# A change to a kernel

A Trainium2 kernel in Tile. Each change is traced through the code before it is run; then its result is given, and at the end why.

## The inputs

From the reference program:

~~~python
D_MODEL = 1024
BATCH = 1
SEQ = 128
DEPTH = 2
DEC_BATCH = 1
DEC_SEQ = 512
PAST_LEN = 128
GRID_W = 64
Q_BLOCK = 128
HEAD_DIM = 64
GA_HEADS = 8
GA_KV_HEADS = 2
NA_HEADS = 8
NA_WIN_ROWS = 8
NA_WIN_COLS = 16
SSM_WIDTH = 512
SSM_GROUP_CH = 16
SSM_GROUPS = SSM_WIDTH // SSM_GROUP_CH
SSM_STATE = 64
D_FF = 2816
N_BRANCH = 3
ROPE_THETA = 10000.0
EPS = 1e-6
STEP_MIN = 1e-3
STEP_MAX = 1e-1
GA_Q_W = GA_HEADS * HEAD_DIM
GA_KV_W = GA_KV_HEADS * HEAD_DIM
NA_W = NA_HEADS * HEAD_DIM
IN_SPLITS = (GA_Q_W, GA_KV_W, GA_KV_W, SSM_WIDTH, NA_W, NA_W, NA_W, N_BRANCH * D_MODEL)
IN_WIDTH = GA_Q_W + 2 * GA_KV_W + SSM_WIDTH + 3 * NA_W + N_BRANCH * D_MODEL
kernel_name = 'hybrid_flow_trunk_step'
~~~

The reference program's inputs, by name, type and shape:

~~~text
x_prompt: float32 [1, 128, 1024]
x_sample: float32 [1, 512, 1024]
c: float32 [1, 1024]
cache_ga_k: float32 [1, 2, 128, 2, 64]
cache_ga_v: float32 [1, 2, 128, 2, 64]
cache_na_k: float32 [1, 2, 128, 8, 64]
cache_na_v: float32 [1, 2, 128, 8, 64]
state_ssm_re: float32 [1, 2, 2, 32, 64]
state_ssm_im: float32 [1, 2, 2, 32, 64]
c_ctx: float32 [1024]
w_mod: float32 [2, 1024, 6144]
b_mod: float32 [2, 6144]
norm_g: float32 [2, 4, 1024]
w_in: float32 [2, 1024, 5888]
qk_norm_g: float32 [2, 2, 64]
na_rpb: float32 [2, 8, 15, 31]
ssm_lam_re: float32 [2, 2, 32, 64]
ssm_lam_im: float32 [2, 2, 32, 64]
ssm_log_step: float32 [2, 2, 32]
ssm_b_re: float32 [2, 2, 32, 64, 16]
ssm_b_im: float32 [2, 2, 32, 64, 16]
ssm_c_re: float32 [2, 2, 32, 16, 64]
ssm_c_im: float32 [2, 2, 32, 16, 64]
ssm_d: float32 [2, 512]
w_glu: float32 [2, 512, 512]
w_br_a: float32 [2, 512, 1024]
w_br_b: float32 [2, 512, 1024]
w_br_c: float32 [2, 512, 1024]
w_out: float32 [2, 1024, 1024]
w_up: float32 [2, 1024, 5632]
conv_w: float32 [2, 3, 5632]
conv_b: float32 [2, 5632]
w_down: float32 [2, 2816, 1024]
~~~

## The kernel

This version passes the check below. Parts that the changes do not touch are left out, as marked.

~~~python
from contextlib import ExitStack
import numpy as np
import concourse.bass as bass
import concourse.tile as tile
from concourse import mybir
from concourse.masks import make_identity
F = mybir.dt.float32
R = mybir.dt.float32r
I32 = mybir.dt.int32
ALU = mybir.AluOpType
AF = mybir.ActivationFunctionType
AX = mybir.AxisListType
NL = 2
D = 1024
NT = 640
HA = 384
EPS = 1e-6
NFF = 22
CP = 643
MAGIC = 12582912.0
INV_2PI = 0.15915494309189535
PI_C1 = 6.28125
PI_C2 = 0.0019350051879882812
PI_C3 = 3.019916050561733e-07
HALF_PI = 1.5707963267948966
PI_MAX = 3.1415925
RSQ_C = float(2.0 ** -64.5 / 2.0886)
HALVES = ((0, HA), (HA, NT - HA))
B_LRE, B_LIM, B_LST, B_H0, B_SD, B_CW, B_CB, B_BM, B_NG, NBLOB = (
    0, 64, 128, 192, 256, 260, 392, 436, 484, 516)
AHEAD = (14, 12)
EARLY = (4, 2)
HALF_U = (0, 4)
HALF_UP = 5
KEEP = {8: 7, NFF: 3}
GROUPS = {8: ((0, 1), (2,), (3, 4)), NFF: ((0, 1, 2), (3, 4))}
ORDER = {8: (range(8), range(1, 8), (1, 2, 7, 6, 5, 4, 3, 0)), NFF: (range(NFF), range(NFF - 1, -1, -1))}
NCH = NL * (134 + sum(k - n for k, n in KEEP.items()))
class Trunk:
    def __init__(self, tc, A, O):
        self.tc, self.nc, self.A, self.O = tc, tc.nc, A, O
        self.held, self.place = {}, {}
        self.keys, self.kept = [], {}
    def top(self):
        return self.tc.high_priority()
    def run_all(self, gen):
        for _ in gen:
            pass
    def weave(self, gen, bg, rate):
        due = 0.0
        for _ in gen:
            due += rate
            while due >= 1.0:
                next(bg, None)
                due -= 1.0
            yield
        yield from bg
    def ps(self):
        self.n_ps += 1
        if self.n_ps % 3 == 0 and not self.apart:
            return self.m1()
        return self.p_mm.tile([128, 512], F, tag="mm", name="mm", bufs=2)
    def m1(self):
        return self.p_m1.tile([128, 512], F, tag="m1", name="m1")
    def tq(self):
        return self.p_tq.tile([128, 512], F, tag="tq", name="tq")
    def px(self):
        return self.p_mx.tile([128, 512], F, tag="mx", name="mx")
    def tp(self, name="tp"):
        return self.p_tp.tile([128, 512], F, tag="tp", name=name)
    def tt(self, out, a, b, op):
        return self.nc.vector.tensor_tensor(out=out, in0=a, in1=b, op=op)
    def mul(self, out, a, b):
        self.tt(out, a, b, ALU.mult)
    def add(self, out, a, b):
        self.tt(out, a, b, ALU.add)
    def sub(self, out, a, b):
        return self.tt(out, a, b, ALU.subtract)
    def ts(self, out, a, s1, op0, s2=None, op1=None):
        if op1 is None:
            self.nc.vector.tensor_scalar(out=out, in0=a, scalar1=s1, scalar2=None, op0=op0)
        else:
            self.nc.vector.tensor_scalar(out=out, in0=a, scalar1=s1, scalar2=s2, op0=op0, op1=op1)
    def stt(self, out, a, s, b, op0, op1):
        self.nc.vector.scalar_tensor_tensor(out=out, in0=a, scalar=s, in1=b, op0=op0, op1=op1)
    def cpy(self, out, a):
        self.nc.vector.tensor_copy(out=out, in_=a)
    def act(self, out, a, func=AF.Copy, scale=None, bias=None, accum=None):
        kw = {}
        if scale is not None:
            kw["scale"] = scale
        if bias is not None:
            kw["bias"] = bias
        if accum is not None:
            kw["accum_out"] = accum
        return self.nc.scalar.activation(out=out, in_=a, func=func, **kw)
    def memset(self, out, value):
        self.nc.vector.memset(out, value)
    def dma(self, out, in_):
        return self.nc.sync.dma_start(out=out, in_=in_)
    def st(self, shape, tag):
        return self.p_st.tile(shape, F, tag=tag, name=tag)
    def split(self, hi, lo, src, scale=None):
        if scale is None:
            return self.act(hi, src), self.sub(lo, src, hi.bitcast(F))
        else:
            self.act(hi, src, scale=scale)
            self.stt(lo, src, scale, hi.bitcast(F), ALU.mult, ALU.subtract)
    def rsqrt(self, ss, n, count, tag):
        ms, y, t = (self.st([128, n], f"rs{x}{tag}") for x in "myt")
        self.ts(ms, ss, 1.0 / count, ALU.mult, EPS, ALU.add)
        self.nc.vector.tensor_scalar(
            out=t.bitcast(I32), in0=ms.bitcast(I32), scalar1=1, scalar2=0x7FFFFFFF,
            op0=ALU.logical_shift_right, op1=ALU.bitwise_xor)
        self.ts(y, t, RSQ_C, ALU.mult)
        for _ in range(3):
            self.stt(t, y, -0.5, y, ALU.mult, ALU.mult)
            self.mul(t, t, ms)
            self.stt(y, t, 1.5, y, ALU.add, ALU.mult)
        return y
    def ws_init(self):
        self.third = None
        self.n_load = self.n_prep = self.n_use = 0
        self.raw_t, self.hl_t = {}, {}
    def ws_load(self, upto):
        while self.n_load < min(upto, NCH):
            if self.n_load in self.hl_t:
                self.n_load += 1
                continue
            pool = self.p_raw
            if self.third is not None and self.n_load % 3 == 2:
                pool = self.third
            t = pool.tile([128, 1024], F, tag="raw", name="raw")
            self.last_ws = self.dma(t, self.A["wst"][self.n_load])
            self.raw_t[self.n_load] = t
            self.n_load += 1
    def ws_prep(self, upto):
        while self.n_prep < min(upto, NCH):
            i = self.n_prep
            self.ws_load(i + 1)
            if i not in self.hl_t:
                if i in self.place:
                    hi, lo = self.place.pop(i)
                else:
                    hi = self.p_hi.tile([128, 1024], R, tag="hi", name="hi")
                    lo = self.p_lo.tile([128, 1024], R, tag="lo", name="lo")
# ... lines 147 to 153 left out
    def ws_early(self, first, n, pool):
        for i in range(first, first + n):
            raw = self.p_raw.tile([128, 1024], F, tag="raw", name="raw")
            self.dma(raw, self.A["wst"][i])
            self.hl_t[i] = [pool.tile([128, 1024], R, tag=f"{x}{i % 2}", name=f"e{x}") for x in ("hi", "lo")]
            self.split(*self.hl_t[i], raw)
    def ws_next(self, *key):
        i = self.n_use
        self.keys.append(key)
        with self.top():
            self.ws_prep(i + 3)
            self.ws_load(i + 5)
        self.n_use += 1
        return self.hl_t.pop(i)
    def w_view(self, K, *key):
        return [t.rearrange("p (k c) -> p k c", k=K) for t in self.ws_next(*key)]
    def w_pair(self, *key):
        t2 = [t.rearrange("p (j k c) -> p j k c", j=2, k=4) for t in self.ws_next(*key)]
        return [[t[:, j] for t in t2] for j in range(2)]
    def mm(self, out, lhsT, rhs, start, stop):
        return self.nc.tensor.matmul(out=out, lhsT=lhsT, rhs=rhs, start=start, stop=stop)
    def transpose(self, out, in_):
        return self.nc.tensor.transpose(out, in_, self.ident)
    def fm_half(self, out, w, a, K, c, n):
        wh, wl = w
        for k in range(K):
            ah, al = (x[:, c:c + n] for x in a(k))
            self.mm(out, wh[:, k, :], ah, k == 0, False)
            self.mm(out, wh[:, k, :], al, False, False)
            self.last_mm = self.mm(out, wl[:, k, :], ah, False, k == K - 1)
    def fm_quarters(self, items):
        banks = (self.ps(), self.ps(), self.ps(), self.tq())
        W = [self.w_view(8, *key) for key, _ in items]
# ... lines 187 to 203 left out
        for i, hf in order:
# ... lines 205 to 251 left out
    def extra(self):
        es = self.es_x = ExitStack()
        self.p_mx = self.pool(es, "mx", 2, space=bass.MemoryType.PSUM)
        self.p_tq = self.pool(es, "tq", space=bass.MemoryType.PSUM)
        self.p_m1 = self.pool(es, "m1", space=bass.MemoryType.PSUM)
        self.apart = False
    def pool(self, es, name, bufs=1, **kw):
        return es.enter_context(self.tc.tile_pool(name=name, bufs=bufs, **kw))
    def scratch(self):
        return self.p_d.tile([128, 1024], F, tag="scratch", name="scratch")
    def slot_m(self, dt=F):
        return self.p_s.tile([128, 8, NT], dt, tag="m", name="m")
    def slot_a(self, shape, dt=F):
        return self.p_s.tile(shape, dt, tag="a", name="a")
    def slot_v(self):
        return self.p_s.tile([128, 6, NT], F, tag="v", name="v")
    def alloc_h(self):
        self.h = [self.p_h.tile([128, 8, NT], R, tag=f"h{i}", name="h") for i in range(2)]
    def setup(self):
        nc, A, c = self.nc, self.A, self.p_c
        dt = lambda shape, name: self.p_d.tile(shape, F, name=name)
# ... lines 273 to 283 left out
        cc = c.tile([128, 16], F, name="cc")
        self.dma(cc, A["cc"])
        self.sgn = c.tile([128, 1], F, name="sgn")
        self.dmask = c.tile([128, 16], F, name="dmask")
        self.ident = c.tile([128, 128], F, name="ident")
# ... lines 289 to 291 left out
        self.scv = c.tile([128, 8, 32], F, name="scv")
# ... lines 293 to 297 left out
        with ExitStack() as es:
# ... lines 299 to 301 left out
            def load(i):
                vec, half = i % 2, i // 2
                t = pool.tile([128, 8, 512], F, tag="wm", name="wm", bufs=3)
                src = A["wmod"][0, vec].rearrange("k p c -> p k c")
                for k in (0, 4):
                    self.first = self.dma(t[:, k:k + 4], src[:, k:k + 4, half * 512:half * 512 + 512])
                wm.append(t)
# ... lines 309 to 326 left out
            def unit(i):
                acc = accs[i] = self.px()
                for k in range(8):
                    for q in range(4):
                        self.mm(acc[32 * q:32 * q + 32, 0:128], self.scv[:, k, :],
                                wm[i][:, k, q * 128:q * 128 + 128], k == 0, k == 7)
            def columns(i):
                self.mod_columns(0, i % 2, accs[i], 128, slice(4 * (i // 2), 4 * (i // 2) + 4), pool)
# ... lines 335 to 385 left out
    def load_blob(self, l):
        t = self.p_c.tile([128, NBLOB], F, tag=f"blob{l}", name=f"blob{l}")
        self.dma(t, self.A["blob"][l])
        self.blob[l] = t
        self.modc[l] = self.p_c.tile([128, 6, 2, 8], F, tag=f"modc{l}", name=f"modc{l}")
    def mod_columns(self, l, vec, acc, n, kb, pool):
        sb = pool.tile([128, 128], F, tag="ad", name="adsb")
        self.act(sb, acc[:, :n])
        self.transpose(acc[:, 256:384], sb)
        self.mod_store(l, vec, acc, n, kb)
    def mod_store(self, l, vec, acc, n, kb):
        nb = n // 128
        src = acc[:, 256:256 + n].rearrange("p (b q r) -> p b q r", b=nb, r=32)[:, :, :, 0:2]
        dst = self.modc[l][:, vec, :, kb].rearrange("p s (q b) -> p b q s", b=nb)
        col = lambda c0: (self.blob[l][:, c0:c0 + 8][:, kb].rearrange("p (q b) -> p b q", b=nb)
                          .unsqueeze(3).to_broadcast([128, nb, 4, 2]))
        self.add(dst, src, col(B_BM + vec * 8))
        if vec in (1, 4):
            self.ts(dst, dst, 1.0, ALU.add)
            self.mul(dst, dst, col(B_NG + 8 * (0 if vec == 1 else 2)))
    def adaln(self, todo, pool, bank, size, bufs):
        groups = [(l, v, list(range(k, min(k + size, 8)))) for l, v in todo for k in range(0, 8, size)]
        chunks = iter([(l, v, k) for l, v in todo for k in range(8)])
        raws = []
        def load():
            i = next(chunks, None)
            if i is not None:
                raws.append(pool.tile([128, 1024], F, tag="ar", name="ar", bufs=bufs))
                self.dma(raws[-1], self.A["wmod"][i])
        for _ in range(bufs - size):
            load()
        for l, v, ks in groups:
            for _ in ks:
                load()
                yield
            ts = [(k, raws.pop(0)) for k in ks]
            acc = bank()
            with self.top(), ExitStack() as es:
                es.enter_context(self.tc.issue_after(self.last_mm.ins))
                for i, (k, t) in enumerate(ts[-1:] + ts[:-1]):
                    for q in range(4):
                        x = self.mm(acc[32 * q:32 * q + 32, 0:256], self.scv[:, k, :], t[:, q * 256:q * 256 + 256],
                                    i == 0, i == len(ks) - 1)
                    if i == 0:
                        es.enter_context(self.tc.issue_after(x.ins))
                if ks[0] == 0:
                    part = pool.tile([128, 256], F, tag="ap", name="ap")
                    self.act(part, acc[:, 0:256])
                else:
                    self.add(part, part, acc[:, 0:256])
            if ks[-1] < 7:
                continue
            if v in (2, 5):
                gb = pool.tile([128, 1024], F, tag="ar", name="gb", bufs=bufs)[:, 0:512].rearrange("p (j c) -> p j c", j=2)
                self.dma(gb, self.A["gb"][l, v // 3])
                self.add(part, part, gb[:, 0])
                self.mul(part, part, gb[:, 1])
                for s in range(2):
                    self.dma(self.ggd[l][v // 3][s].rearrange("o (q c) -> (o q) c", q=4), part[s::32, :])
                continue
            for c in (0, 128):
                self.transpose(acc[:, 256 + c:384 + c], part[:, c:c + 128])
            self.mod_store(l, v, acc, 256, slice(0, 8))
    def norm_in(self, t, xt, xn, rs, l, which):
# ... lines 450 to 452 left out
        h32 = self.p_t.tile([128, 8, 128], F, tag="h32", name="h32", bufs=2)
# ... lines 454 to 468 left out
    def tails(self, outs, xt, nxt):
        n, cp = len(outs), {}
        ss = self.st([128, 3, 2], "ss1")
        with self.top():
            for i, (t, o) in enumerate(outs.items()):
                cp[t] = self.p_t.tile([128, D], F, tag="cp", name="cp", bufs=3)
                for hf in range(2):
                    c = slice(hf * 512, hf * 512 + 512)
                    junk = self.p_t.tile([128, 512], F, tag="jk", name="jk")
# ... lines 478 to 496 left out
    def tok_down(self, name, l, K, src, tiles, outs, order, last):
        parts, order = {}, list(order)
        def tiles_of(k):
            return (0, 1, 2) if K == 8 and k == 0 and tiles == (0, 1) else tiles
        def prep(i):
            if i < len(order):
                k = order[i]
                ts = tiles_of(k)
                c0, n = ts[0] * 128, len(ts) * 128
                hi = self.p_sp.tile([128, HA], R, tag="sph", name="sph")
                lo = self.p_sp.tile([128, HA], R, tag="spl", name="spl")
                s, sc = src(k, c0, n)
                self.split(hi[:, :n], lo[:, :n], s, sc)
                parts[k] = hi, lo
        def flags(t):
            self.n_mm[t] = self.n_mm.get(t, 0) + 1
            return self.n_mm[t] == 1, self.n_mm[t] == K
# ... lines 514 to 551 left out
    def out_phase(self, name, K, src, l, which, nxt):
        if which == 0:
            room = [self.slot_a([128, 5, 1024], R), self.p_s.tile([128, 3, 1024], R, tag="v", name="keep")]
# ... lines 555 to 566 left out
        with ExitStack() as es:
            self.p_t = self.pool(es, "tail", side="right")
            self.gg = [self.p_t.tile([128, D], F, tag=f"gg{s}", name="gg") for s in range(2)]
# ... lines 570 to 573 left out
            for tiles, order in zip(GROUPS[K], ORDER[K]):
# ... lines 575 to 582 left out
                xt = {t: self.p_t.tile([128, D], F, tag="x", name="xt", bufs=3) for t in tiles}
# ... lines 584 to 598 left out
    def mixer(self, l):
        with ExitStack() as ey:
            p_y = self.pool(ey, "y")
            with ExitStack() as ek, ExitStack() as ec:
                p_z = self.pool(ek, "z")
                zt = p_z.tile([128, 5, NT], F, tag="zt", name="zt")
                va = p_z.tile([128, 6, 128], F, tag="va", name="va")
                HS = self.slot_a([128, 82, 2, 32])
                U = self.slot_v().rearrange("p a (b c) -> p a b c", c=80) if l else self.U0
# ... lines 608 to 616 left out
                p_k = self.pool(ek, "kst")
                p_q = self.pool(ek, "ga")
                with ExitStack() as eb:
                    p_b = self.pool(eb, "s5b", side="right")
                    with self.top():
                        self.s5_scan(l, p_z, HS)
                    self.dma(self.O["ssm"][l], HS[:, 16].rearrange("p r g -> p (r g)"))
                    zq, zkv = self.zqkv(l, zt, va)
                    self.run_all(zq)
                    self.run_all(zkv)
                    self.gqa_prep(l, p_k, p_y, zt)
                    self.apart = True
                    self.es_x.close()
                    p_sc = self.pool(ec, "sc", 2, space=bass.MemoryType.PSUM)
                    gqa = self.gqa(p_q, p_sc, zt, va)
                    if l == 0:
                        p_mod = self.pool(ec, "mod")
                        gqa = self.weave(gqa, self.adaln([(0, v) for v in (2, 3, 4, 5)], p_mod, self.tp, 3, 3), 1.6)
                    self.run_all(gqa)
                    self.M = self.slot_m()
                    gates = self.gates(l, p_q)
                    for _ in range(AHEAD[l]):
                        next(gates)
                    for _ in self.s5_out(l, p_b, HS):
                        next(gates, None)
                with ExitStack() as eg:
                    G = self.glu(l, self.pool(eg, "gelu", side="right"))
# ... lines 644 to 647 left out
            with ExitStack() as en:
                p_na = self.pool(en, "na")
                self.VN = self.p_s.tile([128, 6, 512], F, tag="v", name="vn")
# ... lines 651 to 653 left out
    def dense_gqa(self, l, G):
        yield from self.br(l, 1, lambda k: (G[:, 0, k], G[:, 1, k]))
        self.Ga = self.slot_a([128, 8, NT])
        for j in range(8):
            self.dma(self.Ga[:, j], self.gd[0][j])
    def gates(self, l, pool):
        items = []
        for b, js in ((1, range(8)), (0, range(8)), (2, range(EARLY[l]))):
            for j in js:
                def evac(half, ps, c, n, b=b, j=j):
                    if b == 1:
                        self.act(self.M[:, j, c:c + n], ps, AF.Tanh, scale=0.5)
                        return
                    t = pool.tile([128, n], F, tag=f"gst{half}", name="gst")
                    self.act(t, ps, AF.Tanh, scale=0.5)
                    self.dma(self.gd[b][j][:, c:c + n], t)
                items.append((("gate", l, b, j), evac))
        return self.fm_run(items)
    def mix_out(self, l):
        M = self.M
        self.out_phase("w_out", 8, lambda k, c, n: (M[:, k, c:c + n], 0.5), l, 0, (l, 1))
    def zu(self, l, U):
        items = self.zu_items(l, U)
        if l == 0:
            yield from self.zu0
            items = items[2:]
        yield from self.fm_run(items, HALF_U[l])
    def zu_items(self, l, U):
        items = []
        for j in range(4):
            def evac(half, ps, c, n, j=j):
                u = U[:, j]
                self.act(u[:, :, c // 8:(c + n) // 8].rearrange("p t c -> p c t"),
                         ps.rearrange("p (c t) -> p c t", t=8))
                if half == 1:
                    self.dma(self.ud[j].rearrange("t p c -> p t c"), u)
            items.append((("zu", l, j), evac))
        return items
    def zqkv(self, l, zt, va):
        def copy(t, dst, src):
            if t % 2:
                self.cpy(dst, src)
            else:
                self.act(dst, src)
        def ev_q(t, o):
            copy(t, zt[:, t, 0:512], o)
        def ev_kv(t, o):
            self.act(zt[:, t, 512:640], o[:, 0:128])
            copy(t, va[:, t], o[:, 128:256])
            if t == 0:
                self.dma(self.O["ga_v"][l], va[:, 0])
        self.dma(va[:, 5], self.A["cva"][l])
        return self.tm_run("zq", l, 2, 512, ev_q), self.tm_run("zkv", l, 4, 256, ev_kv)
    def nv(self, l, VN):
        def evac(t, o):
            self.act(VN[:, t], o)
            if t == 0:
                self.dma(self.O["na_v"][l], VN[:, 0])
        self.dma(VN[:, 5], self.A["cvn"][l])
        return self.tm_run("nv", l, 2, 512, evac)
    def gate(self, l, b, dst, js=range(8)):
        items = []
        for j in js:
            def evac(half, ps, c, n, j=j):
                self.act(dst[:, j, c:c + n], ps, AF.Tanh, scale=0.5)
            items.append((("gate", l, b, j), evac))
        return self.fm_run(items)
    def br(self, l, b, y, G=None):
        M = self.M
        for jj in range(4):
            w2 = self.w_pair("br", l, b, jj)
            for j in range(2 * jj, 2 * jj + 2):
                for c, n in HALVES:
# ... lines 727 to 729 left out
                    with self.top():
                        if G is None:
                            self.stt(m, m, 1.0, ps[:, :n], ALU.add, ALU.mult)
                        else:
                            g = G[:, j, c:c + n]
                            self.stt(g, g, 1.0, ps[:, :n], ALU.add, ALU.mult)
                            self.add(m, m, g)
                yield
    def scores(self, out, q, k, klo, qv, kv):
        self.mm(out, qv(q), kv(k), True, False)
        self.mm(out, qv(q), kv(klo), False, True)
    def transpose_P(self, parts, pool, npt):
        pt = []
        for g in range(0, len(parts), 4):
            n = len(parts[g:g + 4])
            tp = self.tp("PT")
            for i, x in enumerate(parts[g:g + 4]):
                self.transpose(tp[:, i * 128:i * 128 + 128], x)
            sb = pool.tile([128, 512], F, tag="PT", name="PT", bufs=npt)
            self.act(sb[:, :n * 128], tp[:, :n * 128])
            pt.extend(sb[:, i * 128:i * 128 + 128] for i in range(n))
        return pt
    def softmax(self, P, src, nk):
        m, sm, r = (self.st([128, 2], x) for x in ("mx", "sm", "rc"))
        for hh in range(2):
            c = slice(hh, hh + 1)
            wide = len(src[hh].shape) == 3
            self.nc.vector.tensor_reduce(out=m[:, c], in_=src[hh], axis=AX.XY if wide else AX.X, op=ALU.max, negate=True)
            o = P[:, hh, :nk]
            self.act(o.rearrange("p (b c) -> p b c", b=2) if wide else o, src[hh], AF.Exp, bias=m[:, c],
                     accum=sm[:, c])
            self.nc.vector.reciprocal(out=r[:, c], in_=sm[:, c])
            self.ts(P[:, hh, :nk], P[:, hh, :nk], r[:, c], ALU.mult)
    def pv(self, o, units, v):
        with ExitStack() as es:
            first = True
            for u in range(len(units) - 1, -1, -1):
                tiles, pt = units[u]
                n = len(tiles)
                for i in range(n - 1, -1, -1):
                    for hh in range(2):
                        x = self.mm(o[hh * 64:hh * 64 + 64, u * 128:u * 128 + 128], v(tiles[i], hh), pt[2 * i + hh],
                                    i == n - 1, i == 0)
                    if first:
                        es.enter_context(self.tc.issue_after(x.ins))
                        first = False
        self.last_mm = x
    def gqa(self, pool, p_sc, zt, va):
        for p in range(4):
            q = self.stack(pool, zt, p)
            for t in (1, 2, 3, 4, 0):
                self.gqa_unit(pool, p_sc, p, t, q, va)
                yield
    def gqa_prep(self, l, pool, p_y, zt):
        nc, A = self.nc, self.A
        tab = p_y.tile([128, 5, 512], F, tag="y1", name="ropes")
        jk = tab[:, 3:5].rearrange("p a b -> p (a b)")[:, 0:NT]
        rope = tab[:, 0].rearrange("p (s t d) -> p s t d", s=2, t=4)
        GC, GS = (tab[:, i].rearrange("p (t q d) -> p t q d", t=4, q=2) for i in (1, 2))
        self.dma(tab[:, 0], A["rope"].rearrange("p s t d -> p (s t d)"))
        g = tab[:, 4, 256:384].rearrange("p (a d) -> p a d", a=2)
        ck2 = tab[:, 4, 0:256].rearrange("p (a k) -> p a k", a=2)
        self.dma(g.rearrange("p a d -> p (a d)"), A["qkg"][l].to_broadcast([128, 128]))
        kst = self.kst = pool.tile([128, 4, 768], R, tag="kst", name="kst")
        gsw = g.rearrange("p q (a f n) -> p q a f n", a=2, f=2)[:, :, :, ::-1, :]
        for q in range(2):
            self.mul(GC[:, :, q, :], rope[:, 0], g[:, q:q + 1, :].to_broadcast([128, 4, 64]))
            for t in range(4):
                self.mul(GS[:, t, q, :].rearrange("p (a f n) -> p a f n", a=2, f=2),
                         rope[:, 1, t].rearrange("p (a f n) -> p a f n", a=2, f=2), gsw[:, q])
        ss = self.st([128, 5, 10], "ssq")
        for t in range(5):
            self.act(jk, zt[:, t], AF.Square)
            nc.vector.tensor_reduce(out=ss[:, t, :], in_=jk.rearrange("p (h d) -> p h d", d=64), axis=AX.X, op=ALU.add)
        rs = self.rsqrt(ss.rearrange("p t h -> p (t h)"), 50, 64, "q").rearrange("p (t h) -> p t h", t=5)
        for t in range(5):
            z3 = zt[:, t].rearrange("p (h d) -> p h d", d=64)
            self.mul(z3, z3, rs[:, t, :].unsqueeze(2).to_broadcast([128, 10, 64]))
            for q, h0, nh in ((0, 0, 8), (1, 8, 2)):
                zz = z3[:, h0:h0 + nh]
                if t == 0:
                    self.mul(zz, zz, g[:, q:q + 1, :].to_broadcast([128, nh, 64]))
                else:
                    j3 = jk.rearrange("p (h d) -> p h d", d=64)[:, :nh]
                    v5 = lambda x: x.rearrange("p h (a f n) -> p h a f n", a=2, f=2)
                    gs = GS[:, t - 1, q, :].rearrange("p (a f n) -> p a f n", a=2, f=2)
                    self.mul(v5(j3), v5(zz)[:, :, :, ::-1, :], gs.unsqueeze(1).to_broadcast([128, nh, 2, 2, 16]))
                    self.mul(zz, zz, GC[:, t - 1, q:q + 1, :].to_broadcast([128, nh, 64]))
                    self.add(zz, zz, j3)
            if t == 0:
                self.dma(self.O["ga_k"][l], zt[:, 0, 512:640])
        b = self.transposed(zt, 512, self.tq)
        for kv in range(2):
            for o in (0, 64):
                self.dma(ck2[o:o + 64, kv], A["ckt"][l][kv * 64:kv * 64 + 64])
        for b, c, n in b:
            for kv in range(2):
                r = slice(kv * 64, kv * 64 + 64)
                for o in (0, 64):
                    hi, lo = (kst[o:o + 64, i + kv, c:c + n] for i in (0, 2))
                    self.act(hi, b[r, :n])
                    self.sub(lo, b[r, :n], hi.bitcast(F))
        hi, lo = (kst[:, i:i + 2, 640:768] for i in (0, 2))
        self.act(hi, ck2)
        self.sub(lo, ck2, hi.bitcast(F))
        self.ya = p_y.tile([128, 4, NT], F, tag="y1", name="ya")
    def transposed(self, zt, c0, bank):
        b = []
        for ts in ((0, 1, 2, 3), (4,)):
            b.append(bank())
            for t in ts:
                self.transpose(b[-1][:, (t % 4) * 128:(t % 4 + 1) * 128], zt[:, t, c0:c0 + 128])
        return (b[0], 0, 512), (b[1], 512, 128)
    def stack(self, pool, zt, p):
        q = pool.tile([128, 2, NT], R, tag="qst", name="qst")
        r0 = 64 * (p // 2)
        for b, c, n in self.transposed(zt, p * 128, self.tp):
            for hh in range(2):
                r = slice(hh * 64, hh * 64 + 64)
                hi, lo = slice(r0, r0 + 64), slice(64 - r0, 128 - r0)
                self.act(q[hi, hh, c:c + n], b[r, :n], scale=0.125)
                self.stt(q[lo, hh, c:c + n], b[r, :n], 0.125, q[hi, hh, c:c + n].bitcast(F), ALU.mult, ALU.subtract)
        return q
    def gqa_unit(self, pool, p_sc, p, t, q, va):
        kv = p // 2
        k, klo = self.kst[:, kv], self.kst[:, 2 + kv]
        nk = 640 if t else 128
        qv = lambda x: x[:, t * 128:t * 128 + 128]
        sc = []
        for hh in range(2):
            sc.append(p_sc.tile([128, 1024], F, tag="sc", name="sc"))
            for a, c0, n in ((0, 128, 320), (512, 448, 320)) if t else ((0, 0, 128),):
                self.scores(sc[hh][:, a:a + n], q[:, hh], k, klo, qv, lambda x: x[:, c0:c0 + n])
        P = pool.tile([128, 2, 640], F, tag="P", name="P", bufs=2)
        self.softmax(P, [x.rearrange("p (b c) -> p b c", b=2)[:, :, :320] if t else x[:, :128] for x in sc], nk)
        pt = self.transpose_P([P[:, hh, kt * 128:kt * 128 + 128] for kt in range(nk // 128) for hh in range(2)], pool, 3)
        o = self.tp("y")
        self.pv(o, [([1, 2, 3, 4, 5] if t else [0], pt)], lambda vt, hh: va[:, vt, kv * 64:kv * 64 + 64])
        c = t * 128
        self.act(self.ya[:, p, c:c + 128], o[:, 0:128])
    def neighbourhood(self, l, p_na, p_y, Ga):
        ops = self.na_operands(0, p_na)
        self.nmask = p_na.tile([128, 2, 256], F, tag="nmask", name="nmask")
        self.dma(self.nmask, self.A["nmask"])
        yield from self.na_proj(l, 0, ops)
        ya = self.na_parts(1, p_na)
        for p in range(4):
            self.split(*ya(p), self.ya[:, p])
        yc = p_y.tile([128, 4, NT], F, tag="y1", name="yc")
        self.na_pair(p_na, yc, 0, ops)
        yield from self.br(l, 0, ya, Ga)
        Gc = self.slot_a([128, 8, NT])
        late = list(range(EARLY[l], 8))
        for j in range(EARLY[l]):
            self.dma(Gc[:, j], self.gd[2][j])
        for p, js in ((1, ()), (2, late[:2]), (3, late[2:])):
            ops = self.na_operands(p, p_na)
            yield from self.na_proj(l, p, ops)
            self.na_pair(p_na, yc, p, ops)
            yield from self.gate(l, 2, Gc, js)
        ycr = self.na_parts(0, p_na)
        for p in range(4):
            self.split(*ycr(p), yc[:, p])
        yield from self.br(l, 2, ycr, Gc)
    def na_pair(self, pool, yc, p, ops):
        q, kk, bias, _, _ = ops
        due = []
        for b in (4, 0, 1, 2, 3):
            nk = 128 if b == 4 else 384
            qc = 0 if b == 4 else 192 + 128 * b
            qv = lambda x: x[:, qc:qc + 128]
            def kv(x):
                if b == 3:
                    return x[:, 128:896].rearrange("p (u v) -> p u v", v=128)[:, 0::2, :]
                c0 = (128, 256, 512, 0, 0)[b]
                return x[:, c0:c0 + nk]
            P = pool.tile([128, 2, 384], F, tag="P", name="Pn", bufs=2)
            for hh in range(2):
                sc = self.tq() if (5 * hh + b) % 3 == 0 else self.px()
                self.scores(sc[:, 0:nk], q[hh], kk[:, hh], kk[:, 2 + hh], qv, kv)
                cc = 0 if b == 4 else 128 if b % 2 else 256
                if b < 4:
                    bb = bias[:, hh, 1 if b == 3 else 0, :].rearrange("p (r g c) -> p g r c", r=8, g=4)
                    for c0, g0, ng in ((0, 0, 2), (256, 2, 2)) if b % 2 else ((0, 0, 4),):
                        v = lambda x: x[:, c0:c0 + 64 * ng].rearrange("p (g r c) -> p g r c", g=ng, r=8)
                        self.add(v(P[:, hh]), v(sc), bb[:, g0:g0 + ng])
                self.act(P[:, hh, cc:cc + 128], sc[:, cc:cc + 128])
            self.softmax(P, [P[:, hh, :nk] for hh in range(2)], nk)
            n = nk // 128
            pt = self.transpose_P([P[:, hh, i * 128:i * 128 + 128] for i in range(n) for hh in range(2)], pool, 5)
            tiles = ([1, 2, 5], [2, 5, 3], [3, 4, 5], [1, 5, 4], [0])[b]
            due.append((b, tiles, pt))
            if len(due) < 2 and b != 3:
                continue
            o = self.tp("y")
            self.pv(o, [x[1:] for x in due], lambda vt, hh: self.VN[:, vt, (2 * p + hh) * 64:(2 * p + hh) * 64 + 64])
            y = yc[:, p]
            for i, (b2, _, _) in enumerate(due):
                c = slice(i * 128, i * 128 + 128)
                if b2 == 3:
                    self.act(y[:, 576:640], o[:, i * 128:i * 128 + 64])
                    self.act(y[:, 128:192], o[:, i * 128 + 64:i * 128 + 128])
                else:
                    q0 = 0 if b2 == 4 else 192 + 128 * b2
                    self.act(y[:, q0:q0 + 128], o[:, c])
            due = []
    def na_bias(self, l):
        rp = self.A["rpbp"]
        td = self.scratch().rearrange("p c -> (p c)")[0:122880].rearrange("(q h k) -> q h k", h=8, k=480)
        for q0, n, o in ((0, 8, 8), (8, 8, -16), (16, 16, 0)):
            src = bass.AP(tensor=rp.tensor, offset=rp[l].offset + 23 + o, ap=[[64, 120], [-1, n], [1, 32]])
            self.dma(td[q0:q0 + n].rearrange("q h (d k) -> (h d) q k", k=32), src)
        for kind in range(2):
            for part in range(2):
                q0 = 16 + part * 8 if kind == 0 else 8 - part * 8
                t8 = td[q0:q0 + 8, :, 224:480]
                src = bass.AP(tensor=t8.tensor, offset=t8.offset, ap=[[480, 64], [-32, 8], [1, 256]])
                self.dma(self.bx[kind][part * 64:part * 64 + 64].rearrange("(r q) h k -> (q h) r k", r=8), src)
    def na_tiles(self, i, pool, dt=R):
        return (pool.tile([128, 4992], R, tag=f"set{i}", name="set"),
                pool.tile([128, 1408], dt, tag=f"sf{i}", name="sf"))
    def na_operands(self, p, pool):
        t, f = self.na_tiles(p % 2, pool, F)
        kk = t[:, 0:3584].rearrange("p (i c) -> p i c", i=4)
        q = [t[:, 3584 + i * 704:4288 + i * 704] for i in range(2)]
        ck2 = f[:, 1024:1280].rearrange("p (h k) -> p h k", h=2)
        return q, kk, f[:, 0:1024].rearrange("p (h i k) -> p h i k", h=2, i=2), ck2, f[:, 1280:1408]
    def na_parts(self, i, pool):
        t, f = (x[:, :n].rearrange("p (i k c) -> p i k c", i=2, c=NT)
                for x, n in zip(self.na_tiles(i, pool), (3840, 1280)))
        return lambda k: [t[:, i, k] if k < 3 else f[:, i, 0] for i in range(2)]
    def na_proj(self, l, p, ops):
        q, kk, bias, ck2, kc = ops
        for hh in range(2):
            for o in (0, 64):
                self.dma(ck2[o:o + 64, hh], self.A["cknt"][l, p][hh * 64:hh * 64 + 64])
        for kind in range(2):
            self.dma(bias[:, :, kind, :], self.bx[kind][:, 2 * p:2 * p + 2, :])
        def evac_q(half, ps, c, n):
            for hh in range(2):
                r, o = slice(hh * 64, hh * 64 + 64), slice(64 - hh * 64, 128 - hh * 64)
                for s, w, d in ((0, n, c), (128, 64, NT))[:2 - half]:
                    src, hi = ps[r, s:s + w], q[hh][r, d:d + w]
                    self.act(hi, src, scale=0.125)
                    self.stt(q[hh][o, d:d + w], src, 0.125, hi.bitcast(F), ALU.mult, ALU.subtract)
        def evac_k(half, ps, c, n):
            c += 128 * half
            for hh in range(2):
# ... lines 978 to 992 left out
    def s5_params(self, l, pool):
        nc, blob = self.nc, self.blob[l]
        lre, lim, lst = (blob[:, o:o + 64] for o in (B_LRE, B_LIM, B_LST))
        tmp = pool.tile([128, 11, 64], F, tag="tmp", name="s5t")
# ... lines 997 to 1001 left out
        PW = pool.tile([128, 2, 9, 64], F, tag="PW", name="PW")
# ... lines 1003 to 1017 left out
        W = pool.tile([128, 4, 64], F, tag="W", name="W")
# ... lines 1019 to 1041 left out
        A8 = self.p_c.tile([128, 3, 32], F, tag=f"A8{l}", name="A8")
# ... lines 1043 to 1047 left out
    def s5_bbar(self, sp, blk, pool):
        W = self.w4.rearrange("p i (d g) -> p i d g", d=2)
        wv = lambda i: W[:, i, :, blk * 8:blk * 8 + 8].unsqueeze(3).to_broadcast([128, 2, 8, 16])
        x = pool.tile([128, 2, 8, 16], F, tag="bx", name="bx")
        out = []
        for n, (a, b, op) in enumerate(((0, 3, ALU.add), (2, 1, ALU.subtract))):
            o = pool.tile([128, 2, 8, 16], F, tag=f"bS{n}", name="bS")
            self.mul(o, wv(a), sp[:, n])
            self.mul(x, wv(b), sp[:, 1 - n])
            self.tt(o, o, x, op)
            out.append(o)
        return out
    def pw_view(self, ri, d, g0, n, ks):
        v = self.pw[:, ri, ks, d * 32 + g0:d * 32 + g0 + n].rearrange("p k g -> p g k")
        return v.unsqueeze(3).to_broadcast(list(v.shape) + [16])
    def s5_bases(self, l):
# ... lines 1064 to 1067 left out
        for blk in range(4):
            sps.append(pool.tile([128, 2, 2, 8, 16], F, tag="s5p", name="s5p", bufs=2))
# ... lines 1070 to 1073 left out
        for blk in range(4):
            sp = sps[blk]
            bS, bSp = self.s5_bbar(sp, blk, pool)
            bz = pool.tile([128, 2, 4, 2, 32], F, tag=f"bz{blk}", name="bz")
# ... lines 1078 to 1082 left out
            for d in range(2):
                for hf in range(2):
# ... lines 1085 to 1089 left out
                    BT = pool.tile([128, 512], F, tag="BT", name="BT", bufs=2)
# ... lines 1091 to 1093 left out
    def s5_product(self, pool, blk, d, hf, n, ks, r, im, room=None):
        gs = slice(hf * 4, hf * 4 + 4)
        t2 = pool.tile([128, 4, 9, 16], F, tag="pr2", name="pr2")[:, :, 0:n]
        o = (room or pool).tile([128, 4, 9, 16], F, tag="pr", name="pr", bufs=2)[:, :, 0:n]
        bc = lambda x: x[:, d, gs].unsqueeze(2).to_broadcast([128, 4, n, 16])
        self.mul(o, self.pw_view(0, d, blk * 8 + hf * 4, 4, ks), bc(r))
        self.mul(t2, self.pw_view(1, d, blk * 8 + hf * 4, 4, ks), bc(im))
        self.add(o, o, t2)
        return o
    def s5_taps(self, l, bank, room):
        pool = self.p_s5
        for blk in range(4):
            sp = pool.tile([128, 2, 2, 8, 16], F, tag="s5p", name="s5p", bufs=2)
            self.dma(sp.rearrange("p a d g h -> p (a d g h)"), self.A["s5p"][l, blk][:, 512:1024])
            cS = pool.tile([128, 2, 2, 8, 16], F, tag="cS", name="cS")
# ... lines 1109 to 1111 left out
            for d in range(2):
                for hf in range(2):
                    ks = slice(0, 9) if d == 0 else slice(8, None, -1)
                    CL = self.s5_product(pool, blk, d, hf, 9, ks, cS[:, 0], cS[:, 1], d and room).rearrange("p g k h -> p g (k h)")
# ... lines 1116 to 1128 left out
            Kc = pool.tile([128, 15, 16], F, tag="Kc", name="Kc")
# ... lines 1130 to 1138 left out
    def s5_pre(self, l, es, bank):
        self.p_s5 = self.pool(es, "s5pre", side="right")
        room = self.pool(es, "taps", side="right")
        yield from self.s5_bases(l)
        yield from self.s5_taps(l, bank, room)
    def u_load(self, U, blk, g0=0, n=8):
        src = self.ud[blk].rearrange("t (h g) c -> (t h) g c", g=8)
        self.dma(U, src[:, g0:g0 + n])
        return U
    def s5_sums(self, l, us, HS):
        self.memset(HS[:, 0], 0.0)
        self.cpy(HS[:, 17].rearrange("p r g -> p (r g)"), self.blob[l][:, B_H0:B_H0 + 64])
        bts = self.p_s.tile([128, 10, 4, 128], F, tag="m", name="bts")
        for i in range(0, 16, 2):
            blk, d = i // 4, i // 2 % 2
            if i % 4 == 0:
                U = self.u_load(us[:, 4 + blk % 2], blk)
            E = []
# ... lines 1157 to 1182 left out
    def s5_scan(self, l, pool, HS):
        a8 = self.a8[l]
        for s in range(64):
            n = 2 if s < 16 else 1
            cur, nxt = (HS[:, s + o::17][:, :2] if n == 2 else HS[:, s + 17 + o:s + 18 + o] for o in (0, 1))
            x, y = (pool.tile([128, 2, 2, 32], F, tag="sx", name="sx", bufs=2)[:, :n] for _ in range(2))
            self.mul(x, cur, a8[:, 0].unsqueeze(1).unsqueeze(1).to_broadcast([128, n, 2, 32]))
            self.mul(y, cur[:, :, ::-1], a8[:, 1:3].unsqueeze(1).to_broadcast([128, n, 2, 32]))
            self.add(nxt, nxt, x)
            self.add(nxt, nxt, y)
    def s5_states(self, blk, hf, pool, HS):
        HK = pool.tile([128, 2, 2, 2, 80], F, tag="HK", name="HK", bufs=2)
        for d in range(2):
            g0 = d * 16 + blk * 4 + hf * 2
            for par in range(2):
                for ri in range(2):
                    hv = HS[par * 64:par * 64 + 64, :, ri, g0:g0 + 2].rearrange("p s g -> p g s")
                    dst = HK[ri * 64:ri * 64 + 64, d, :, par]
                    dl = dst[:, :, 16:80].rearrange("p a (g r) -> p a g r", g=8)
                    lat = hv[:, :, 17:81].rearrange("p a (r g) -> p a g r", r=8)
                    if d == 0:
                        self.act(dst[:, :, 0:16], hv[:, :, 0:16])
                        self.act(dl, lat)
                    else:
                        self.act(dst[:, :, 0:16], hv[:, :, 15::-1])
                        self.act(dl, lat[:, :, ::-1, ::-1])
        return HK
    def s5_out(self, l, pool, HS):
        ring = self.slot_v().rearrange("p a b -> p (a b)")
        for blk in range(4):
            md = self.md[blk].rearrange("t h g c -> (t h) g c")
            dst = self.yd[blk].rearrange("t (h g) c -> (t h) g c", g=8)
            for hf in range(2):
                CL = [ring[:, 1152 * hf + 576 * d:1152 * hf + 576 * d + 576] for d in range(2)]
                for d in range(2):
                    self.dma(CL[d], self.cd[blk][d][:, hf])
                CL = [x.rearrange("p (g c) -> p g c", g=4) for x in CL]
                Mt = ring[:, 2304 + 512 * hf:2816 + 512 * hf].rearrange("p (g c) -> p g c", g=4)
                self.dma(Mt, md[:, hf * 4:hf * 4 + 4])
                U = self.u_load(pool.tile([128, 4, 80], F, tag="U", name="U", bufs=2), blk, hf * 4, 4)
                HK = self.s5_states(blk, hf, pool, HS)
                ps = self.ps()
                for g in range(4):
# ... lines 1226 to 1229 left out
                ys = pool.tile([128, 320], F, tag="ys", name="ys", bufs=2)
                q = pool.tile([128, 320], F, tag="ys", name="q", bufs=2)
                self.act(ys, ps[:, 0:320])
                self.act(q, ys, AF.Square)
                self.ts(q, q, 0.044715, ALU.mult, 1.0, ALU.add)
                self.mul(q, q, ys)
                self.act(q, q, AF.Tanh, scale=0.7978845608028654)
                self.stt(ys, q, 1.0, ys, ALU.add, ALU.mult)
                self.dma(dst[:, hf * 4:hf * 4 + 4], ys.rearrange("p (g c) -> p g c", g=4))
                yield
    def natural(self, y, c=0, n=NT):
        return y.rearrange("p (t c) -> p c t", t=8)[:, c // 8:(c + n) // 8]
    def glu(self, l, pool):
        yp = self.slot_v()[:, 0:4]
        G = self.slot_a([128, 2, 4, NT], R)
        ct = lambda x: x.rearrange("p (c t) -> p c t", t=8)
        for j in range(4):
            self.dma(yp[:, j].rearrange("p (t c) -> p t c", t=8), self.yd[j].rearrange("t p c -> p t c"))
# ... lines 1248 to 1251 left out
        for c, n in HALVES:
            for j in range(4):
                ps = self.ps()
                with self.top():
                    self.fm_half(ps[:, :n], w[j], lambda k: (G[:, 0, k], G[:, 1, k]), 4, c, n)
                    th = pool.tile([128, HA], F, tag="th", name="ths", bufs=2)[:, :n]
# ... lines 1258 to 1264 left out
    def ffn(self, l):
# ... lines 1266 to 1271 left out
        with ExitStack() as es:
# ... lines 1273 to 1277 left out
            for i in range(3):
                us.append(p_u.tile([128, CP], F, tag=f"u{i}", name="u"))
# ... lines 1280 to 1301 left out
    def up_phase(self, l, f, us, pool, blob, ahead):
        items = []
        for i in range(2 * NFF):
            j, g = divmod(i, 2)
            ci = j + NFF * g
            def evac(half, ps, c, n, i=i, ci=ci, g=g, j=j):
# ... lines 1308 to 1313 left out
                cv = pool.tile([128, CP], F, tag=f"c{g}{j % 2}", name="c")
# ... lines 1315 to 1329 left out
PERM = np.arange(512).reshape(8, 8, 8).transpose(1, 0, 2).reshape(-1)
SWAP = np.arange(512).reshape(4, 8, 16).transpose(0, 2, 1).reshape(-1)
OUTS = {"y": (5, 128, 1024), "ga_k": (2, 128, 128), "ga_v": (2, 128, 128), "na_kt": (2, 4, 128, 128),
        "na_v": (2, 128, 512), "ssm": (2, 128, 64)}
INS = {"x": (5, 128, 1024), "cc": (128, 16), "wmod": (NL, 6, 8, 128, 1024), "gb": (NL, 2, 128, 2, 256),
# ... lines 1335 to 1337 left out
def rope_tables():
    t = np.arange(512)
    pos = np.stack([t // 64, t % 64]).astype(np.float32)
    inv = (np.float32(10000.0) ** (-np.arange(16, dtype=np.float32) / np.float32(16))).astype(np.float32)
    ang = pos[:, :, None] * inv
    cos, sin = np.cos(ang).astype(np.float32), np.sin(ang).astype(np.float32)
    c, s = np.zeros((2, 512, 2, 2, 16), np.float32)
    for a in range(2):
        for f in range(2):
            c[:, a, f], s[:, a, f] = cos[a], sin[a] * (2 * f - 1)
    return np.stack([v.reshape(512, 64)[PERM].reshape(4, 128, 64) for v in (c, s)]).transpose(2, 0, 1, 3)
def na_mask():
    m = np.full((128, 2, 8, 32), -1e30, np.float32)
    for p in range(128):
        part, c = divmod(p, 64)
        first = part * 8 + c % 8
        m[p, 0, :, first:first + 16] = 0
        m[p, 1, :, 16 - 16 * part:32 - 16 * part] = 0
    return m.reshape(128, 2, 256)
def fm(w):
    return w.reshape(-1, 128, w.shape[1]).transpose(1, 0, 2).reshape(128, -1)
# ... lines 1359 to 1381 left out
def lay_out(inputs, keys):
    f = lambda k: np.asarray(inputs[k])
    A = {}
# ... lines 1385 to 1424 left out
    A["dmask"] = np.tile(np.eye(16, dtype=np.float32), (8, 1))
    return {k: np.ascontiguousarray(v) for k, v in A.items()}
def kernel(**inputs):
# ... lines 1428 to 1430 left out
    A = {k: nc.dram_tensor(f"in_{k}", v, F, kind="ExternalInput").ap() for k, v in INS.items()}
    O = {k: nc.dram_tensor(f"out_{k}", v, F, kind="ExternalOutput").ap() for k, v in OUTS.items()}
# ... lines 1433 to 1447 left out
~~~

## The check

Each version is built for the chip and then run in the instruction-level simulator with its race detector on. The run must end, and the outputs must be finite and agree with the reference within bounds. A version can fail by a data race, a semaphore race, a deadlock, NaN or inf, wrong values, a read of memory that it has not written, or a refusal by the build. The simulator fills memory that was never written with NaN and refuses most reads of bytes that still belong to an earlier tile. Tile gives a tile its slot at its first write; tiles of one tag take their slots in the order in which the code first writes them, while other ready work may be reordered; a deadlock over slots is found when the kernel is built. The race detector takes semaphore waits and drains, with what follows from them, as order. Queue order serves between TensorE's matmuls and transposes, except in the row-tile case below; on another engine it does not order a compute instruction's write after an earlier compute instruction's read, whatever the distance. It also counts as data races, when nothing orders them, two engines on one PSUM bank and 32-partition quadrant, reads included; two matmuls from different row tiles of one tiling mode into one bank and quadrant; and two Pool instructions in which different Q7 cores both read or both write the same 16 partitions, the cores being counted from each operand's start partition. A wait on an engine's compute instruction covers its earlier compute instructions. Most reads of SBUF or PSUM bytes last written under another tensor's name are refused, padding included.

## Change 1, to the kernel above

~~~diff
--- before.py
+++ after.py
@@ -32,6 +32,7 @@
 EARLY = (4, 2)
 HALF_U = (0, 4)
 HALF_UP = 5
+RUNS = (((1, 2), (3, 4), (0,)), ((1, 2), (3, 4, 0)))
 KEEP = {8: 7, NFF: 3}
 GROUPS = {8: ((0, 1), (2,), (3, 4)), NFF: ((0, 1, 2), (3, 4))}
 ORDER = {8: (range(8), range(1, 8), (1, 2, 7, 6, 5, 4, 3, 0)), NFF: (range(NFF), range(NFF - 1, -1, -1))}
@@ -628,7 +629,7 @@
                     self.apart = True
                     self.es_x.close()
                     p_sc = self.pool(ec, "sc", 2, space=bass.MemoryType.PSUM)
-                    gqa = self.gqa(p_q, p_sc, zt, va)
+                    gqa = self.gqa(l, p_q, p_sc, zt, va)
                     if l == 0:
                         p_mod = self.pool(ec, "mod")
                         gqa = self.weave(gqa, self.adaln([(0, v) for v in (2, 3, 4, 5)], p_mod, self.tp, 3, 3), 1.6)
@@ -664,7 +665,7 @@
                     if b == 1:
                         self.act(self.M[:, j, c:c + n], ps, AF.Tanh, scale=0.5)
                         return
-                    t = pool.tile([128, n], F, tag=f"gst{half}", name="gst")
+                    t = self.pt_tile(pool, 2 * half or 4, 4, 1 + len(RUNS[l][-1]))[:, :n]
                     self.act(t, ps, AF.Tanh, scale=0.5)
                     self.dma(self.gd[b][j][:, c:c + n], t)
                 items.append((("gate", l, b, j), evac))
@@ -738,17 +739,21 @@
     def scores(self, out, q, k, klo, qv, kv):
         self.mm(out, qv(q), kv(k), True, False)
         self.mm(out, qv(q), kv(klo), False, True)
-    def transpose_P(self, parts, pool, npt):
+    def transpose_P(self, parts, pool, npt, nh):
         pt = []
         for g in range(0, len(parts), 4):
             n = len(parts[g:g + 4])
             tp = self.tp("PT")
             for i, x in enumerate(parts[g:g + 4]):
                 self.transpose(tp[:, i * 128:i * 128 + 128], x)
-            sb = pool.tile([128, 512], F, tag="PT", name="PT", bufs=npt)
+            sb = self.pt_tile(pool, n, npt, nh)
             self.act(sb[:, :n * 128], tp[:, :n * 128])
             pt.extend(sb[:, i * 128:i * 128 + 128] for i in range(n))
         return pt
+    def pt_tile(self, pool, n, npt, nh):
+        if n == 2:
+            return pool.tile([128, 256], F, tag="PTh", name="PTh", bufs=nh)
+        return pool.tile([128, 512], F, tag="PT", name="PT", bufs=npt)
     def softmax(self, P, src, nk):
         m, sm, r = (self.st([128, 2], x) for x in ("mx", "sm", "rc"))
         for hh in range(2):
@@ -774,11 +779,25 @@
                         es.enter_context(self.tc.issue_after(x.ins))
                         first = False
         self.last_mm = x
-    def gqa(self, pool, p_sc, zt, va):
+    def gqa(self, l, pool, p_sc, zt, va):
         for p in range(4):
             q = self.stack(pool, zt, p)
-            for t in (1, 2, 3, 4, 0):
-                self.gqa_unit(pool, p_sc, p, t, q, va)
+            for ts in RUNS[l]:
+                units = []
+                for t in ts:
+                    units.append(self.gqa_unit(pool, p_sc, p, t, q, 1 + len(RUNS[l][-1])))
+                    if t != ts[-1]:
+                        yield
+                o = self.tp("y")
+                c = p // 2 * 64
+                self.pv(o, units, lambda vt, hh: va[:, vt, c:c + 64])
+                y, n = self.ya[:, p], 128 * len(ts)
+                if ts[-1]:
+                    self.act(y[:, ts[0] * 128:ts[0] * 128 + n], o[:, 0:n])
+                else:
+                    if n > 128:
+                        self.act(y[:, ts[0] * 128:NT], o[:, 0:n - 128])
+                    self.act(y[:, 0:128], o[:, n - 128:n])
                 yield
     def gqa_prep(self, l, pool, p_y, zt):
         nc, A = self.nc, self.A
@@ -850,7 +869,7 @@
                 self.act(q[hi, hh, c:c + n], b[r, :n], scale=0.125)
                 self.stt(q[lo, hh, c:c + n], b[r, :n], 0.125, q[hi, hh, c:c + n].bitcast(F), ALU.mult, ALU.subtract)
         return q
-    def gqa_unit(self, pool, p_sc, p, t, q, va):
+    def gqa_unit(self, pool, p_sc, p, t, q, nh):
         kv = p // 2
         k, klo = self.kst[:, kv], self.kst[:, 2 + kv]
         nk = 640 if t else 128
@@ -862,11 +881,8 @@
                 self.scores(sc[hh][:, a:a + n], q[:, hh], k, klo, qv, lambda x: x[:, c0:c0 + n])
         P = pool.tile([128, 2, 640], F, tag="P", name="P", bufs=2)
         self.softmax(P, [x.rearrange("p (b c) -> p b c", b=2)[:, :, :320] if t else x[:, :128] for x in sc], nk)
-        pt = self.transpose_P([P[:, hh, kt * 128:kt * 128 + 128] for kt in range(nk // 128) for hh in range(2)], pool, 3)
-        o = self.tp("y")
-        self.pv(o, [([1, 2, 3, 4, 5] if t else [0], pt)], lambda vt, hh: va[:, vt, kv * 64:kv * 64 + 64])
-        c = t * 128
-        self.act(self.ya[:, p, c:c + 128], o[:, 0:128])
+        parts = [P[:, hh, kt * 128:kt * 128 + 128] for kt in range(nk // 128) for hh in range(2)]
+        return [1, 2, 3, 4, 5] if t else [0], self.transpose_P(parts, pool, 4, nh)
     def neighbourhood(self, l, p_na, p_y, Ga):
         ops = self.na_operands(0, p_na)
         self.nmask = p_na.tile([128, 2, 256], F, tag="nmask", name="nmask")
@@ -916,10 +932,10 @@
                 self.act(P[:, hh, cc:cc + 128], sc[:, cc:cc + 128])
             self.softmax(P, [P[:, hh, :nk] for hh in range(2)], nk)
             n = nk // 128
-            pt = self.transpose_P([P[:, hh, i * 128:i * 128 + 128] for i in range(n) for hh in range(2)], pool, 5)
+            pt = self.transpose_P([P[:, hh, i * 128:i * 128 + 128] for i in range(n) for hh in range(2)], pool, 4, 3)
             tiles = ([1, 2, 5], [2, 5, 3], [3, 4, 5], [1, 5, 4], [0])[b]
             due.append((b, tiles, pt))
-            if len(due) < 2 and b != 3:
+            if b not in (1, 3):
                 continue
             o = self.tp("y")
             self.pv(o, [x[1:] for x in due], lambda vt, hh: self.VN[:, vt, (2 * p + hh) * 64:(2 * p + hh) * 64 + 64])
@@ -1219,7 +1235,9 @@
                 CL = [x.rearrange("p (g c) -> p g c", g=4) for x in CL]
                 Mt = ring[:, 2304 + 512 * hf:2816 + 512 * hf].rearrange("p (g c) -> p g c", g=4)
                 self.dma(Mt, md[:, hf * 4:hf * 4 + 4])
-                U = self.u_load(pool.tile([128, 4, 80], F, tag="U", name="U", bufs=2), blk, hf * 4, 4)
+                U = pool.tile([128, 4, 80], F, tag="U", name="U") if hf else (
+                    ring[:, 3328:3648].rearrange("p (g c) -> p g c", g=4))
+                self.u_load(U, blk, hf * 4, 4)
                 HK = self.s5_states(blk, hf, pool, HS)
                 ps = self.ps()
                 for g in range(4):
~~~

### Trace

1. Hunks in diff order.
   - `RUNS` gives the query-tile runs per layer: layer 0 `(1,2),(3,4),(0,)`, layer 1 `(1,2),(3,4,0)`.
   - `mixer` passes `l` to `gqa`.
   - `gates.evac` takes staging from `pt_tile` (tags PT and PTh of pool `ga`); tags gst0 and gst1 disappear.
   - `transpose_P` gains `nh`. `pt_tile` sends two-part groups to PTh `[128,256]`, the rest to PT `[128,512]`.
   - `gqa` holds the units of a run, then one `pv` into one `tp` bank, then one or two copies into `ya`.
   - `gqa_unit` returns `(tiles, pt)`; PT bufs go from 3 to 4.
   - `na_pair`: PT bufs 5 to 4, PTh 3; flush now after b=1 and b=3.
   - `s5_out`: U for hf=0 moves into `ring[:, 3328:3648]`; pool tag U drops from two buffers to one.

2. Staging in `gates`. `2 * half or 4` gives 4 at half 0 and 2 at half 1. Half 0 gets PT, 512 wide, sliced to 384. Half 1 gets PTh, 256 wide, sliced to 256. The widths come from `HALVES = ((0, HA), (HA, NT - HA))`, that is 384 and 256. The body of `fm_run` is left out, but `[:2 - half]` in `evac_q` shows that half is the integer 0 or 1. The activation writes the same `t` that the DMA then reads.

3. Are tag settings consistent within one pool? In `ga`, `gqa` passes `1 + len(RUNS[l][-1])` and `gates` passes the same expression: layer 0 gives 1+1=2, layer 1 gives 1+3=4. PT is always 4. In `na`, 4 and 3 come from one call. No tag has two sizes.

4. Can a run hold more slots than its tag has? A unit with t≠0 has nk=640, 10 parts, groups 4, 4, 2: two PT and one PTh. Unit t=0 has 2 parts: one PTh.
   - Layer 0, run (1,2): 4 PT of 4, 2 PTh of 2. Run (3,4): the same. Run (0,): 1 PTh.
   - Layer 1, run (3,4,0): 4 PT of 4, 3 PTh of 4.
   - `na_pair` order is 4,0,1,2,3. Run (4,0,1): b=4 has one PTh, b=0 and b=1 one PT and one PTh each; 2 PT of 4, 3 PTh of 3. Run (2,3): 2 and 2.
   Each run fits exactly or with room, so `pv` is always reached with its operands allocated.

5. Does a full PT ring tie up `tp`? At the next run's first unit, the copy `self.act(sb...)` waits for a PT slot, released only by the previous `pv`. That `pv` needs its `o = self.tp("y")`. In code order `o` is first written before the next run's `tp("PT")`, so `o` has its slot first. The remaining `pv` matmuls need no further slot, so they can finish and release PT. The next transposes may precede some of them on TensorE, but those that already have a slot wait for nothing that depends on the `pv`. A transpose still waiting for a slot then gets it only after the `pv` is placed. No cycle.

6. Layer 0 weaves `adaln`, whose `acc` is also a `tp` tile, and a yield now falls between the units of a run. `acc` is written and evacuated within one step of the generator, by `self.act(part, acc[:, 0:256])` or the add, or by `mod_store` before the next yield. It depends on no tile of the open run. Its `issue_after(self.last_mm.ins)` points at an instruction already traced, hence backward.

   Is `last_mm` set before first use? The first gqa yield makes due 1.6: one step. The second yield comes after the first `pv`: due 2.2, two steps, ending at the third load's yield. The first `acc` matmul is reached at the step after that, when `pv` has set `self.last_mm = x`. Yields remain 5 per p, 20 in all, so the rate 1.6 still gives 32 steps.

7. `pv` with several units. Units go from last to first, each at `o[hh * 64:..., u * 128:u * 128 + 128]`; three units use 384 of 512 columns. Could the first_mm of one unit damage another? Per half, the group for u=2 runs i=4..0 (or just one tile) and ends before u=1 starts. The Trainium skill's PSUM page says that first_mm clears the bits of the bank and quadrants, not the data, so finished sums stay. The hh halves lie in quadrants 0-1 and 2-3, so the two interleaved groups do not touch each other's bits. All operands span 128 partitions, hence one row tile only.

8. Copies of `o`. Run (1,2): `y[:, 128:384]` from columns 0:256. Run (3,4): `y[:, 384:640]`. Run (0,): n=128, the inner branch is skipped, `y[:, 0:128]` from `o[:, 0:128]`. Run (3,4,0): n=384; `y[:, 384:640]` from 0:256 and `y[:, 0:128]` from 256:384. Unit u is entry u of ts, so columns match. The second copy reads only columns of u=2, while TensorE may still be writing u=0 in that bank: Tile orders same-bank pairs of two engines within one tensor, so the copies come after. `c = p // 2 * 64` equals the former kv offset.

9. `na_pair` evacuation. Run (4,0,1): i=0 writes `y[:, 0:128]`, i=1 192:320, i=2 320:448. Run (2,3): b=2 writes 448:576; b=3 is i=1 and splits columns 128:192 and 192:256 into 576:640 and 128:192. All 640 columns are covered, and `due` is emptied after each flush.

10. U in the ring. `slot_v` is `[128, 6, 640]`, 3840 elements. CL reaches 1152+576+576=2304, Mt reaches 2816+512=3328, U occupies 3328:3648. There is no overlap and 192 elements remain. `u_load` writes `[128,4,80]` from the same source slice before use. The matmuls of lines 1226 to 1229 are left out; Mt is already a view of the same tile, so a view as operand is ordinary there. The next blk's DMA overwrites the region after those matmuls by Tile's tracked dependency on the tile. For hf=1 the single pool buffer is reused once per blk, the same distance as two alternating buffers gave.

11. Space, per partition. Pool `ga` had 3×2048+1536+1024=8704 bytes for these tags; it now has 8192+2048=10240 in layer 0 and 8192+4096=12288 in layer 1. Pool `s5b` loses 1280. Net growth is 256 bytes in layer 0 and 2304 in layer 1. Layer 1 does not open `mod`, whose `ar` tiles alone take 12288. Pool `na` goes from 10240 to 8192+3072=11264, growth 1024. The totals cannot be formed from the printed lines.

12. Weighing. No certain fault emerged. The riskiest new access is the set of PT/PTh tiles held across a whole run; step 4's counts against bufs 4 and `nh`, with `o` preceding the next transposes in tag order, close it. What remains is an unseen space limit, mainly the extra 1 KiB in `na`, and the unprinted users of U. The forecast is that the version passes, with a refusal for space as the likeliest alternative.

Verdict before the run: it passes the check (chance of passing: 84 in 100).

### Result

The version passed the check.

## Why change 1 passed

A near version deadlocked:

~~~text
DeadlockException: Deadlock detected!
Tile PTh_6066 (needed by I-6067, InstActivation from kernel.py::97) is waiting for a slot of tag 'PTh' (without tag= or offset=, a tile's tag is its name) of pool 'na' (bufs=2); all of that tag's slots are held by PTh_5996, PTh_6030.
Tile sf_7268 (needed by I-7269, InstDMACopy from kernel.py::101) is waiting for a slot of tag 'sf1' of pool 'na' (bufs=1); all of that tag's slots are held by sf_6442.
Tile Pn_6597 (needed by I-6601, InstActivation from kernel.py::97) is waiting for a slot of tag 'P' of pool 'na' (bufs=2); all of that tag's slots are held by Pn_6086, Pn_6120.
[cut]
~~~

From that version to this one:

~~~diff
--- before.py
+++ after.py
@@ -933,5 +933,5 @@
             self.softmax(P, [P[:, hh, :nk] for hh in range(2)], nk)
             n = nk // 128
-            pt = self.transpose_P([P[:, hh, i * 128:i * 128 + 128] for i in range(n) for hh in range(2)], pool, 4, 2)
+            pt = self.transpose_P([P[:, hh, i * 128:i * 128 + 128] for i in range(n) for hh in range(2)], pool, 4, 3)
             tiles = ([1, 2, 5], [2, 5, 3], [3, 4, 5], [1, 5, 4], [0])[b]
             due.append((b, tiles, pt))
~~~

One tight place is `na_pair`. The flush moved from `len(due) < 2` to `if b not in (1, 3)`, so the run b=4, 0, 1 keeps its transposed parts until one `pv` reads them all.

b=4 has nk=128 and two parts: one PTh tile. b=0 and b=1 have nk=384 and six parts, groups of 4 and 2: one PT and one PTh each. The run therefore needs three PTh tiles and two PT tiles at once. `pool, 4, 3` gives three and four; the run b=2, 3 needs two of each.

The near version differs only in `pool, 4, 2`. Its message says PTh_6066, needed by activation I-6067, waits on tag PTh of pool `na` with bufs=2, held by PTh_5996 and PTh_6030. These are likely b=1 waiting on b=4 and b=0. Their reader is the `pv` that comes only after b=1's copy, so neither slot is ever freed. The waits on `sf1` and `P` likely follow from that one.

In `gqa` the count comes from `1 + len(RUNS[l][-1])`: two PTh in layer 0, where the runs need at most two; four in layer 1, where (3, 4, 0) needs three.

The deciding rule, from code and message: a tag needs as many slots as the tiles first written, and not yet released, before the instruction that releases the oldest of them, where that instruction has to wait for those writes. Tile found the cycle while building, so no program exists.

On a chip. No chip run of this version is shown, and a pass in the simulator leaves that open.

The trace in hindsight. The forecast was right. Step 4 decided it: "2 PT of 4, 3 PTh of 3" for the run (4,0,1) is exactly the count that the near version misses by one.

One false step: step 7 says "the group for u=2 runs i=4..0 (or just one tile)". At u=2 stands t=0 in `gqa`, with one tile, or b=1 in `na_pair`, with three (i=2..0); never five. Its conclusion stands.

Step 2 inferred half and widths past the left-out `fm_run`, and step 10 leaned on the left-out matmuls that read U. The pass settles both for the simulator, and the build settles step 11's open space doubt, including the 1024 bytes added in `na`.

To carry over. When a change makes one consumer wait for several units, count for each tag every tile that the longest run writes and holds until that consumer, small leftover groups included, and compare it with that tag's bufs.
